# A change to a kernel

A Trainium2 kernel in raw Bass. Each change is traced through the code before it is run; then its result is given, and at the end why.

## The inputs

From the reference program:

~~~python
D_MODEL = 2048
BATCH = 1
SEQ = 256
DEPTH = 1
MIX_WIDTH = D_MODEL
DIFF_WIDTH = MIX_WIDTH // 2
MLA_WIDTH = MIX_WIDTH - DIFF_WIDTH
DIFF_HEAD_DIM = 64
DIFF_V_DIM = 2 * DIFF_HEAD_DIM
DIFF_HEADS = DIFF_WIDTH // DIFF_V_DIM
DIFF_ROT_DIM = DIFF_HEAD_DIM // 4
ROPE_THETA = 500000.0
LAMBDA_INIT_STD = 0.1
MLA_V_DIM = 128
MLA_HEADS = MLA_WIDTH // MLA_V_DIM
MLA_NOPE_DIM = 128
MLA_ROPE_DIM = 64
MLA_ROPE_THETA = 10000.0
Q_LORA_RANK = D_MODEL // 4
KV_LORA_RANK = D_MODEL // 8
D_FF = 4 * D_MODEL
Q_BLOCK = 128
NORM_EPS = 1e-6
N_MOD = 6
DIFF_Q_COLS = DIFF_HEADS * 2 * DIFF_HEAD_DIM
DIFF_K_COLS = DIFF_HEADS * 2 * DIFF_HEAD_DIM
DIFF_V_COLS = DIFF_HEADS * DIFF_V_DIM
IN_COLS = DIFF_Q_COLS + DIFF_K_COLS + DIFF_V_COLS + Q_LORA_RANK + KV_LORA_RANK + MLA_ROPE_DIM
HEAD_DIM = 128
MOBA_HEADS = 8
MOBA_BLOCK = 256
MOBA_TOPK = 3
DSA_HEADS = 8
IDX_HEADS = 16
IDX_DIM = 64
DSA_TOPK_MAX = 256
D_FF_2 = 4 * D_MODEL
ROPE_THETA_2 = 10000.0
Q_CHUNK = 32
RMS_EPS = 1e-6
def setup_inputs(seed=0):
    out = dict(first_inputs(seed))
    for name, value in second_inputs(seed + 1).items():
        if name != "x":
            out[name + "_2"] = value
    return out
def setup_inputs(seed=0):
    import zlib
    import numpy as np
    out = dict(_drawn_inputs(seed))
    spreads = {}
    factors = {'g_norm_mix': 5.476,
     'lambda_q1': 3.966,
     'lambda_k1': 5.527,
     'lambda_q2': 8.0,
     'lambda_k2': 8.0,
     'g_diff_sub': 4.765,
     'g_q_a': 8.0,
     'g_kv_a': 6.742,
     'g_norm_ffn': 2.827,
     'g_pre_mix_2': 2.905,
     'g_post_mix_2': 16.339,
     'g_pre_ffn_2': 49.662,
     'g_post_ffn_2': 89.151}
    for name, (base, spread) in spreads.items():
        noise = np.random.default_rng([zlib.crc32(name.encode()), seed]).standard_normal(out[name].shape)
        drawn = base * np.exp(spread * noise) if base else spread * noise
        out[name] = __import__('jax').numpy.asarray(drawn.astype(out[name].dtype))
    for name, factor in factors.items():
        out[name] = (out[name] * factor).astype(out[name].dtype)
    return out
~~~

## The kernel

This version passes the check below. Parts that the changes do not touch are left out, as marked.

~~~python
from contextlib import ExitStack
import numpy as np
import concourse.bass as bass
from concourse import mybir
ALU = mybir.AluOpType
ACT = mybir.ActivationFunctionType
AX = mybir.AxisListType
F32 = mybir.dt.float32
F32R = mybir.dt.float32r
I32 = mybir.dt.int32
P = 128
D = 2048
S = 256
QT = S // P
KT = D // P
# ... lines 16 to 19 left out
Q_RANK, KV_RANK = D // 4, D // 8
FF = 4 * D
QUARTERS = FF // D
# ... lines 23 to 31 left out
NC = 512
CHUNK = CK * NC
FULL, HALF = KT // CK, KT // CK // 2
RAW, SPLIT = 4, 4
MIDDLE = 4
START = 4
ADA = 2
# ... lines 39 to 44 stand in the diff
              ("qb", 4, 4 * (Q_RANK // P // CK)), ("kvb", 4, 4), ("out1", 8, 4 * FULL), ("ff1", 8 * QUARTERS, 8 * FULL * QUARTERS),
              ("qk2a", 4, 4 * FULL), ("v2a", 2, 2 * FULL), ("qi2", 2, 2 * FULL), ("ki2", 1, FULL),
              ("qk2b", 4, 4 * FULL), ("v2b", 2, 2 * FULL), ("gates", 8, 8 * FULL), ("moba", 4, 4 * HALF), ("dsa", 4, 4 * HALF), ("o2", 4, 4 * FULL),
              ("ff2", 8 * QUARTERS, 8 * FULL * QUARTERS)]
    first, chunk, group = {}, 0, 0
    for name, groups, chunks in phases:
        first[name] = (chunk, group)
        chunk, group = chunk + chunks, group + groups
    first["end"] = (chunk, group)
    return first
def constants():
    def turn(dim, half, width=P):
        m = np.zeros((P, P), np.float32)
        for j in range(P):
            r = j % dim
            if r < half:
                m[j + half, j] = -1.0
            elif r < 2 * half:
                m[j - half, j] = 1.0
# ... lines 64 to 77 left out
    parts = [("ident", np.eye(P)), ("ones", np.ones((P, P))), ("turn64", turn(64, 32)),
# ... lines 79 to 88 left out
    return np.ascontiguousarray(np.concatenate([m for _, m in parts], 1).astype(np.float32)), at
# ... lines 90 to 102 left out
def build(nc, A, out, at):
# ... lines 104 to 108 left out
    w_ada = [flat("w_ada"), flat("w_ada_2")]
# ... lines 110 to 113 left out
    with ctx:
        def sb(name, shape, dt=F32):
            return ctx.enter_context(nc.sbuf_tensor(name, shape, dt))
        def sem(name):
            return ctx.enter_context(nc.semaphore(name))
# ... lines 119 to 129 left out
        silu = sb("silu", [P, 3 * KT])
# ... lines 131 to 138 left out
        with nc.sbuf_tensor("proj", [P, 56, S], F32) as proj:
# ... lines 140 to 142 left out
        ps = ctx.enter_context(nc.psum_tensor("ps", [P, 8, 512], F32))
# ... lines 144 to 146 left out
        ident, ones = const("ident"), const("ones")
# ... lines 148 to 158 left out
        pair_tiles = [[ada_ring[0][:, :], ada_ring[1][:, :]], [work[:, 0, :], work[:, 1, :]],
# ... lines 160 to 178 left out
        DQ, DK, DV, QL, KL, KPE, VM, QN, QR, KN = 0, 8, 16, 24, 28, 52, 24, 32, 40, 44
# ... lines 180 to 184 left out
        consts_landed, x_landed, out_stored = sem("consts_landed"), sem("x_landed"), sem("out_stored")
        raw_landed = [sem(f"raw_landed{i}") for i in range(RAW)]
        start_landed = [sem(f"start_landed{i}") for i in range(START)]
        ada_landed = [sem(f"ada_landed{i}") for i in range(ADA)]
        hi_ready, lo_ready, weights_used = sem("hi_ready"), sem("lo_ready"), sem("weights_used")
        group_out = sem("group_out")
        squared, ff_hi, gate_exp, gate_plus, gated = (sem(n) for n in ("squared", "ff_hi", "gate_exp", "gate_plus", "gated"))
        relued = sem("relued")
        ada_used, acc_cleared, seg_reduced, mod_ready = (sem(n) for n in ("ada_used", "acc_cleared", "seg_reduced", "mod_ready"))
        wide_ready, rows_summed, rows_copied = sem("wide_ready"), sem("rows_summed"), sem("rows_copied")
        SUMMED = {seg: k + 1 for k, seg in enumerate((4, 5, 6, 7, 8, 9, 10, 11))}
        SUM_BANK = {4: 5, 5: 4, 6: 5, 7: 6, 8: 6, 9: 4, 10: 6, 11: 4}
        TURN_BANK = {4: 7, 5: 7, 6: 4, 7: 5, 8: 7, 9: 4, 10: 7, 11: 7}
        SUM_ROWS = {4: proj[:, 8:10, :], 8: proj[:, 48:50, :], 9: work[:, 0, 0:NC], 10: work[:, 0, 0:NC], 11: work[:, 2, 0:NC]}
        SUM_ROWS.update({5 + k: proj[:, 48 + 2 * k:50 + 2 * k, :] for k in range(3)})
        SUM_ROWS = {seg: v if seg in (9, 10, 11) else v.rearrange("p a n -> p (a n)") for seg, v in SUM_ROWS.items()}
        scale_tiles = ([ada_ring[u][:, :] for u in range(2)]
                      + [proj[:, 8 + 4 * k:12 + 4 * k, :].rearrange("p t n -> p (t n)") for k in range(4)])
        scale_landed = [sem(f"scale_landed{i}") for i in range(6)]
        pair_landed = [sem(f"pair_landed{i}") for i in range(PAIRS)]
        vecs_turned, vecs_ready, silu_exp = (sem(n) for n in ("vecs_turned", "vecs_ready", "silu_exp"))
        lam_exp_in, lam_exp, lam_row, lam_spread, lam_ready = (sem(n) for n in ("lam_exp_in", "lam_exp", "lam_row", "lam_spread", "lam_ready"))
        pos_ready, pos_spread, pos_copied, pool_step, angle_ready, sin_ready = (
            sem(n) for n in ("pos_ready", "pos_spread", "pos_copied", "pool_step", "angle_ready", "sin_ready"))
        x_turned, x_ready = sem("x_turned"), sem("x_ready")
        dve_link = sem("dve_link")
        sq_ready, sq_added, sum_spread, normed, n_hi, acts_ready = (
            sem(n) for n in ("sq_ready", "sq_added", "sum_spread", "normed", "n_hi", "acts_ready"))
        mean_ready, root_taken = sem("mean_ready"), sem("root_taken")
        rows_block, turned_block, mods_block = sem("rows_block"), sem("turned_block"), sem("mods_block")
        y_cleared = sem("y_cleared")
        stat_copied = sem("stat_copied")
        stat_ready, stat_read, rs_diagonal, rs_spread = (sem(n) for n in ("stat_ready", "stat_read", "rs_diagonal", "rs_spread"))
        x_updated = sem("x_updated")
        shift_step, shift_roped = sem("shift_step"), sem("shift_roped")
        turned, rope_step, roped, scored, masked, row_max, neg_max, exp_done, inv_sum, second_scaled, probs_ready = (
            sem(n) for n in ("turned", "rope_step", "roped", "scored", "masked", "row_max", "neg_max", "exp_done",
                             "inv_sum", "second_scaled", "probs_ready"))
        p_turned, pT_ready, pv_done, o_stored = (sem(n) for n in ("p_turned", "pT_ready", "pv_done", "o_stored"))
        dn_sq, dn_sum, dn_diagonal, dn_spread, dn_normed, dn_hi = (
            sem(n) for n in ("dn_sq", "dn_sum", "dn_diagonal", "dn_spread", "dn_normed", "dn_hi"))
        o_hi, o_split = sem("o_hi"), sem("o_split")
        wi_turned, wi_copied, ix_scored, ix_relu, ix_summed = (
            sem(n) for n in ("wi_turned", "wi_copied", "ix_scored", "ix_relu", "ix_summed"))
        y_turned, y_copied = sem("y_turned"), sem("y_copied")
        PARTS = {first[p][0] + c: k for p, k in (("kvlat", 2), ("qb", 4), ("ki2", 2)) for c in range(FULL)}
# ... lines 231 to 238 stand in the diff
        KINDS = {"diff": (0, 4), "mla": (4, 2), "moba": (6, 2), "dsa": (8, 2)}
        SCALE = {"diff": DIFF_DH ** -0.5, "mla": (MLA_NOPE + MLA_ROPE) ** -0.5, "moba": P ** -0.5, "dsa": P ** -0.5}
        def mla_banks(i, t):
            b = 4 + 2 * ((i + t) % 2)
# ... lines 243 to 288 left out
        norm_at = {name: i for i, (name, _) in enumerate(NORMS)}
        block = ctx.enter_context(nc.Block())
        @block.sync
        def _(sp):
            def load(dst, src):
                sp.dma_start(dst, src).then_inc(consts_landed, 16)
# ... lines 295 to 305 left out
            sp.dma_start(xtok(), A["x"][0].rearrange("(t p) d -> p t d", p=P)).then_inc(x_landed, 16)
            def start_slot(n, src):
                if n >= START:
                    sp.wait_ge(ada_used, ADA * (n - START + 1))
                sp.dma_start(start_ring[n % START].rearrange("p (t n) -> p t n", n=src.shape[2]), src).then_inc(start_landed[n % START], 16)
            def scale_tile(k):
                start_slot(k, w_ada[0][k * P:(k + 1) * P, D:2 * D].rearrange("(t p) n -> p t n", p=P))
            def shift_tile(b, m):
                rows = w_ada[0][2 * P * m:2 * P * (m + 1), b * 2 * NC:(b + 1) * 2 * NC]
                start_slot(KT + 8 * b + m, rows.rearrange("(t p) n -> p t n", p=P))
            def chunk(n, d, *parts):
                if n >= RAW:
                    sp.wait_ge(lo_ready, n - RAW + 1 + d)
                for dst, src in parts:
# ... lines 320 to 336 stand in the diff
                    sp.wait_ge(pv_done, 4)
                else:
                    sp.wait_ge(ada_used, ADA * 4 * KT + m - 5)
                sp.dma_start(scale_tiles[m % 6], w_ada[0][k * P:(k + 1) * P, 4 * D + u * half:4 * D + (u + 1) * half])\
                    .then_inc(scale_landed[m % 6], 16)
            def slot(n, width=NC):
                return raw[n % RAW][:, 0:CK * width].rearrange("p (t n) -> p t n", n=width)
            def groups(n0, d, w, col, per, t0=0):
                for u in range(2):
                    for c in range(per):
                        n = n0 + u * per + c
                        chunk(n, d, (slot(n), w[:, bass.ds(t0 + CK * c, CK), bass.ds(col + u * NC, NC)]))
            def loop(phase, w, col, pairs, per=FULL):
                n0 = first[phase][0]
                with sp.Fori(0, pairs) as i:
                    groups(n0, i * (2 * per), w, i * (2 * NC) + col, per)
            w = tiled["w_in"]
            def start_chunk(n):
                b, (c, g) = n // PER_BLOCK, block_chunks[n % PER_BLOCK]
                k = 8 * b + CK * c
                chunk(n, 0, (slot(n), w[:, k:k + CK, g * NC:(g + 1) * NC]))
# ... lines 358 to 361 left out
            for j in range(PER_BLOCK):
# ... lines 363 to 367 left out
            for j in range(PER_BLOCK):
                start_chunk(PER_BLOCK + j)
            for c in range(FULL):
                n = FIRST + c
                chunk(n, 0, (slot(n), w[:, CK * c:CK * c + CK, OPEN * NC:(OPEN + 1) * NC]))
            groups(first["v1"][0], 0, w, 4 * NC, FULL)
            for c in range(FULL):
                n = first["qlat"][0] + c
                chunk(n, 0, (slot(n), w[:, CK * c:CK * c + CK, 6 * NC:7 * NC]))
            for c in range(FULL):
                n = first["kvlat"][0] + c
                rows = w[:, CK * c:CK * c + CK, 7 * NC:7 * NC + 320]
# ... lines 380 to 388 left out
            for c in range(4):
                n = first["kvb"][0] + c
                chunk(n, 0, (slot(n), tiled["w_kv_b"][:, :, c * NC:(c + 1) * NC]))
            for p, (g, q, c) in enumerate(OUT1):
                n = first["out1"][0] + p
                chunk(n, 0, (slot(n), tiled["w_out"][:, CK * c:CK * c + CK, q * NC:(q + 1) * NC]))
# ... lines 395 to 419 left out
            for q in range(4):
                sp.wait_ge(y_copied, QT * (q + 1))
                sp.dma_start(out[0][:, q * NC:(q + 1) * NC].rearrange("(t p) n -> p t n", p=P), out_tok[:, :, q * NC:(q + 1) * NC])\
                    .then_inc(out_stored, 16)
            sp.wait_ge(out_stored, 16 * 4)
        N_CONSTS = 16 * (1 + sum(len(r) for r in VEC_ROWS) + 4 + 1)
        @block.gpsimd
        def _(pool):
            step = [0]
            def segment(n0, w, seg):
                half = D // ADA
                def tile(k, d):
                    for u in range(ADA):
                        pool.wait_ge(ada_used, ADA * (k - 1) + u + 1 + d * ADA)
# ... lines 434 to 468 left out
            for s in range(5, 2 * N_MOD):
                if s == 5:
# ... lines 471 to 473 left out
                    pool.wait_ge(ada_used, ADA * KT * 5)
# ... lines 475 to 482 left out
        def _(act):
            def split_chunk(n, d=0):
# ... lines 485 to 487 left out
                if n >= SPLIT:
                    act.wait_ge(weights_used, n - SPLIT + 1 + d)
                nc.scalar.activation(hi[n % SPLIT][:, :], raw[n % RAW][:, :], ACT.Copy).then_inc(hi_ready, 1)
            def group(n, g, per=FULL, d=0, dg=0, kind="plain", up=0, dup=0, tile=None, batches={}, after={}):
                for c in range(per):
                    split_chunk(n + c + SPLIT, d)
                    if c in after:
                        after[c]()
                    if c in batches:
                        index_relu(batches[c])
                if kind == "up":
                    act.wait_ge(acts_ready, split_done["ffn" if up < 4 * QUARTERS else "preffn"])
                    act.wait_ge(squared, up + 1 + dup)
                    nc.scalar.activation(f_acts[:, tile, 0:S], cross[:, :, :], ACT.Copy).then_inc(ff_hi, 1)
                if kind == "gate":
                    act.wait_ge(weights_used, n + per + d)
                    act.wait_ge(group_out, g)
                    nc.scalar.activation(cross[:, :, :], out_banks(g), ACT.Exp, scale=-1.0).then_inc(gate_exp, 1)
# ... lines 506 to 560 left out
            nc.scalar.activation(silu[:, 0:2 * KT], vecs[:, c0:c0 + 2 * KT], ACT.Exp, scale=-1.0).then_inc(silu_exp, 1)
# ... lines 562 to 572 left out
            def copy_rows(seg):
                act.wait_ge(ada_used, ADA * KT * (seg + 1))
                act.wait_ge(turned_block, BLOCKS + 1) if seg == 2 else act.wait_ge(seg_reduced, seg - 2)
                nc.scalar.activation(mod_rows, ps[:, 6, :], ACT.Copy).then_inc(rows_copied, 1)
            def copy_block(i):
                act.wait_ge(ada_used, ADA * (KT + 8 * i))
# ... lines 579 to 588 left out
            for b in range(BLOCKS):
                n0 = PER_BLOCK * b
# ... lines 591 to 595 left out
                act.wait_ge(mods_block, b + 2)
# ... lines 597 to 600 left out
                for j in range(4, PER_BLOCK - (b == 0)):
                    split_chunk(n0 + j)
            for j in range(SPLIT):
                split_chunk(FIRST + j)
            act.wait_ge(angle_ready, 1)
            nc.scalar.activation(tables[:, :, :], tables[:, :, :], ACT.Sin).then_inc(sin_ready, 1)
            group(FIRST, OPEN)
# ... lines 608 to 618 left out
            def diff_store(i):
                act.wait_ge(pv_done, i + 1)
                nc.scalar.activation(proj[:, DQ + 2 * i:DQ + 2 * i + 2, :], ps[:, 7, :].rearrange("p (j n) -> p j n", n=S), ACT.Copy)\
                    .then_inc(o_stored, 1)
            def diff_step(i, extra={}):
                def at_1():
                    if i > 0:
                        diff_store(i - 1)
                    diff_exp(i, 0)
                hooks = {1: at_1, 4: lambda: diff_exp(i, 1), 5: lambda: diff_pT_copy(i, 0), 7: lambda: diff_pT_copy(i, 1)}
                hooks.update(extra)
                return hooks
            def copy_sums(*segs):
                for seg in segs:
                    act.wait_ge(rows_summed, SUMMED[seg])
                    nc.scalar.activation(SUM_ROWS[seg], ps[:, SUM_BANK[seg], :], ACT.Copy).then_inc(rows_copied, 1)
            def query_latent():
# ... lines 636 to 642 stand in the diff
            def key_latent():
                act.wait_ge(group_out, first["qb"][1])
                square("kvlat", 0, proj[:, KL:KL + 2, :])
            def last_diff():
                diff_store(3)
                copy_rows(3)
            def head_squares():
                act.wait_ge(o_stored, 4)
                for h in range(2):
                    nc.scalar.activation(work[:, h, :], proj[:, DQ + 4 * h:DQ + 4 * h + 4, :], ACT.Square).then_inc(dn_sq, 1)
# ... lines 653 to 738 left out
                        group(n0 + (8 * e + u) * FULL, g0 + 8 * e + u, kind="up", up=up0 + 4 * e + u, tile=slice(4 * u, 4 * u + 4),
                              after={} if u else {2: lambda: copy_sums(5, 6, 7)})
# ... lines 741 to 798 left out
        def _(dve):
# ... lines 800 to 811 left out
            def ada(u, n, place, d=0, dcol=None):
                col = n % KT + KT * (n // KT >= N_MOD)
                col = silu[:, bass.ds((d if dcol is None else dcol) + col, 1)]
                part = work[:, bass.ds(place + u, 1), :]
                dve.wait_ge(ada_landed[u], 16 * (n - 5 * KT + 1) + d * 16)
                dve.wait_ge(ada_used, ADA * (n - 1) + u + 1 + d * ADA)
                V.scalar_tensor_tensor(part, ada_ring[u][:, :].unsqueeze(1), col, part, ALU.mult, ALU.add).then_inc(ada_used, 1)
# ... lines 819 to 823 left out
            def finish_row(seg):
                dve.wait_ge(seg_reduced, seg - 1)
                b = VEC["b_ada"] + seg * KT
                V.tensor_tensor(mods[:, seg * KT:(seg + 1) * KT].rearrange("p (j c) -> p j c", c=4),
                                ps[:, TURN_BANK.get(seg, 7), :].rearrange("p (c j n) -> p n j c", c=4, j=4)[:, 0],
                                vecs[:, b:b + KT].rearrange("p (j c) -> p j c", c=4), ALU.add).then_inc(mod_ready, 1)
            def group(n, g, per=FULL, d=0, dg=0, tiles=4, adas=(), out=None, middle=None, batches={}, after={}, out_first=False):
                halves = ADA * len(adas)
                for c in range(per):
                    if not (out_first and c == per - 1):
                        split_chunk(n + c + SPLIT, d)
                    for h in range(c * halves // per, (c + 1) * halves // per):
                        ada(h % ADA, *adas[h // ADA])
                    if middle is not None and c == MIDDLE + 1:
                        middle()
                    if c in after:
                        after[c]()
                    if c - 1 in batches:
                        index_sum(batches[c - 1])
                dve.wait_ge(weights_used, n + per + d)
                out(out_banks(g, tiles))
                if out_first:
                    split_chunk(n + per - 1 + SPLIT, d)
# ... lines 847 to 869 left out
            def down(tile):
                def run(left):
                    V.tensor_tensor(y[:, tile, :], y[:, tile, :], left, ALU.add).then_inc(group_out, 1)
                return run
            def gates(tile, k):
                def run(left):
                    dve.wait_ge(gate_exp, k + 1)
                    V.tensor_scalar(cross[:, :, :], cross[:, :, :], 1.0, None, ALU.add).then_inc(gate_plus, 1)
# ... lines 878 to 884 left out
            def add_gated(tile, other, k):
                def run(left):
# ... lines 887 to 889 left out
                    V.tensor_tensor(proj[:, tile, :], proj[:, tile, :], cross[:, :, :], ALU.add).then_inc(group_out, 1)
# ... lines 891 to 893 left out
            def add_squares(name, q):
                dve.wait_ge(sq_ready, piece0[name] + q + 1)
                if q:
                    if adds0[name] + q > 1:
                        dve.wait_ge(sq_added, adds0[name] + q - 1)
                    V.tensor_tensor(sq_sum, sq_sum, sq_piece[q % 2][:, :, :], ALU.add).then_inc(sq_added, 1)
# ... lines 900 to 903 left out
            def inverse_root(total, share, dst, mean, tmp):
                roots[0] += 1
                V.tensor_scalar(mean, total, share, EPS, ALU.mult, ALU.add).then_inc(mean_ready, 1)
# ... lines 907 to 949 left out
            cos_m, sin_m, cos_d, sin_d = (tables[:, k, :] for k in range(4))
            cos128, sin128, cos64, sin64 = (const(n) for n in ("cos128", "sin128", "cos64", "sin64"))
            ropes = [0]
            def rope(x, cos, sin, bank=4):
                k, n = ropes[0], x.shape[1]
                ropes[0] += 1
                rot = ps[:, bank:bank + (n + 1) // 2, :].rearrange("p b (j n) -> p (b j) n", n=S)[:, 0:n, :]
                dve.wait_ge(turned, k + 1)
                V.tensor_tensor(cross[:, 0:n, :], rot, spread(sin, n), ALU.mult).then_inc(rope_step, 1)
                V.tensor_tensor(x, x, spread(cos, n), ALU.mult).then_inc(rope_step, 1)
                dve.wait_ge(rope_step, 2 * k + 2)
                V.tensor_tensor(x, x, cross[:, 0:n, :], ALU.add).then_inc(roped, 1)
                dve.wait_ge(roped, k + 1)
            shifts = [0]
            def rope_shifted(x, cos, sin, half):
                n = x.shape[1]
                shifts[0] += 1
                for a in range(0, P, 2 * half):
                    low, high = slice(a, a + half), slice(a + half, a + 2 * half)
# ... lines 969 to 974 left out
                V.tensor_tensor(x, x, cross[:, 0:n, :], ALU.add).then_inc(shift_roped, 1)
# ... lines 976 to 982 left out
            V.tensor_reduce(lam_work[0:1, 128:130], lam_work[0:1, 0:128].rearrange("p (a n) -> p a n", a=2), AX.X, ALU.add).then_inc(lam_exp_in, 1)
            dve.wait_ge(silu_exp, 1)
            dve.wait_ge(vecs_ready, 1)
            link(V.tensor_scalar(silu[:, 0:2 * KT], silu[:, 0:2 * KT], 1.0, None, ALU.add))
            link(V.reciprocal(silu[:, 0:2 * KT], silu[:, 0:2 * KT]))
            link(V.tensor_tensor(silu[:, 0:2 * KT], silu[:, 0:2 * KT], vecs[:, VEC["c"]:VEC["c"] + 2 * KT], ALU.mult))
            link(V.tensor_copy(silu[:, 2 * KT:3 * KT], silu[:, KT:2 * KT]))
            V.tensor_copy(silu_wide[:, :, :], silu[:, 0:KT].unsqueeze(2).to_broadcast([P, KT, 32])).then_inc(wide_ready, 1)
            dve.wait_ge(lam_exp, 1)
            link(V.tensor_tensor(lam_work[0:1, 132:133], lam_work[0:1, 131:132], lam_work[0:1, 130:131], ALU.subtract))
            V.tensor_scalar(lam_work[0:1, 133:134], lam_work[0:1, 132:133], -LAMBDA_INIT, None, ALU.add).then_inc(lam_row, 1)
# ... lines 994 to 1000 left out
            def finish_block(i):
# ... lines 1002 to 1004 left out
                if i == 0:
                    ins = V.tensor_tensor(mods[:, at:at + n].rearrange("p (j c) -> p j c", c=4),
                                          ps[:, 6, :].rearrange("p (c j n) -> p n j c", c=4, j=4)[:, 0],
                                          bias.rearrange("p (j c) -> p j c", c=4), ALU.add)
                else:
                    ins = V.tensor_tensor(mods[:, at:at + n], ps[:, 7, 0:n], bias, ALU.add)
                ins.then_inc(mods_block, 1)
                dve.wait_ge(mods_block, i + 1)
# ... lines 1013 to 1019 left out
                        last.then_inc(normed, 1)
            def block_low(b, c):
                dve.wait_ge(n_hi, split0["mix"] + 4 * b + c + 1)
                for t in range(CK * c, CK * c + CK):
                    k = 8 * b + t
# ... lines 1025 to 1030 stand in the diff
            for b in range(BLOCKS):
                n0 = PER_BLOCK * b
                finish_block(b + 1)
                for c in range(4):
                    split_chunk(n0 + c)
# ... lines 1036 to 1051 stand in the diff
                V.tensor_reduce(small[:, t, 0, :], s, AX.X, ALU.max).then_inc(row_max, 1)
                dve.wait_ge(row_max, 2 * i + t + 1)
                V.tensor_scalar(small[:, t, 1, :], small[:, t, 0, :], -SCALE["diff"], None, ALU.mult).then_inc(neg_max, 1)
            def diff_probs(i, t):
                dve.wait_ge(exp_done, 2 * i + t + 1)
# ... lines 1057 to 1064 left out
                for j in (0, 1):
                    last = V.scalar_tensor_tensor(scores[t][:, j, :], scores[t][:, j, :], small[:, t, 0, j:j + 1],
                                                  scores[t][:, j + 2, :], ALU.mult, ALU.add)
                last.then_inc(probs_ready, 1)
            def diff_step(i, extra={}):
                def at_3():
                    if 3 in extra:
                        extra[3]()
                    diff_max(i, 1)
                hooks = {c: f for c, f in extra.items() if c != 3}
                hooks.update({0: lambda: diff_max(i, 0), 2: lambda: diff_probs(i, 0), 3: at_3, 5: lambda: diff_probs(i, 1)})
                return hooks
            def rope_keys(h):
                return lambda: rope(proj[:, DK + 4 + 2 * h:DK + 6 + 2 * h, :], cos_d, sin_d, 7)
            dve.wait_ge(lam_ready, 1)
            n0, g0 = first["v1"]
            group(n0, g0, out=values(vtok(DV)[:, :, 0:NC]), after=diff_step(0, {1: rope_keys(0), 3: rope_keys(1)}))
            group(n0 + FULL, g0 + 1, out=values(vtok(DV)[:, :, NC:2 * NC]), after=diff_step(1, {3: lambda: finish_row(2)}))
            group(*first["qlat"], out=plain(proj[:, QL:QL + 4, :]), after=diff_step(2))
# ... lines 1084 to 1086 left out
            group(*first["kvlat"], tiles=3, out=kv_latent, after=diff_step(3, {
# ... lines 1088 to 1093 left out
            def key_low():
                latent_low("kvlat", 2, kv_norm_tmp, 12)
                rope(proj[:, KPE:KPE + 1, :], cos_m, sin_m, 6)
# ... lines 1097 to 1105 left out
            def head_norm():
                for h in range(2):
                    dve.wait_ge(dn_spread, h + 1)
                    V.scalar_tensor_tensor(work[:, 4 + h, :], proj[:, DQ + 4 * h:DQ + 4 * h + 4, :].rearrange("p j n -> p (j n)"), gain[:, 0:1],
# ... lines 1110 to 1116 left out
            def scale_ada(m):
                n, u = 4 * KT + m // 2, m % 2
                tile, col, part = scale_tiles[m % 6], silu[:, m // 2:m // 2 + 1], work[:, u, :]
                dve.wait_ge(scale_landed[m % 6], 16 * (m // 6 + 1))
                dve.wait_ge(ada_used, ADA * (n - 1) + u + 1)
                if m < 2:
                    V.tensor_scalar(part, tile, col, None, ALU.mult).then_inc(ada_used, 1)
                else:
                    V.scalar_tensor_tensor(part, tile, col, part, ALU.mult, ALU.add).then_inc(ada_used, 1)
# ... lines 1126 to 1167 left out
            def step_max(i, t):
# ... lines 1169 to 1173 left out
                V.tensor_tensor(scores[t][:, :, 0:k], step_banks(i, t).rearrange("p b (j n) -> p (b j) n", n=S)[:, :, 0:k], spread(mask, 4), ALU.add).then_inc(masked, 1)
# ... lines 1175 to 1308 left out
            index = [tables[:, t, :] for t in range(QT)]
            def index_sum(b):
# ... lines 1311 to 1313 left out
                for j in range(4):
# ... lines 1315 to 1317 left out
                    V.scalar_tensor_tensor(score, index_relued[b % 2][:, j, 0:reach(t)], wi[:, t, h:h + 1], score,
                                           ALU.mult, ALU.add).then_inc(ix_summed, 1)
# ... lines 1320 to 1376 left out
            def post_cols(g, seg, k):
                link(V.tensor_tensor(cols[:, k, :], mods[:, seg * KT:(seg + 1) * KT], vecs[:, VEC[g]:VEC[g] + KT], ALU.mult))
# ... lines 1379 to 1384 left out
            def post(name, bank):
                dve.wait_ge(stat_ready, stat_at[name] + 1)
                inverse_root(stat_cols[:, 0:QT], 1.0 / D, tok(0), tok(1), tok(2))
                spread_root(tok(0))
                dve.wait_ge(rs_spread, spreads[0])
                for q in range(4):
                    tile = slice(4 * q, 4 * q + 4)
                    link(V.tensor_tensor(y[:, tile, :], y[:, tile, :], spread(ps[:, bank, 0:S], 4), ALU.mult))
                    V.tensor_tensor(xT[:, tile, :], xT[:, tile, :], y[:, tile, :], ALU.add).then_inc(x_updated, 1)
# ... lines 1394 to 1408 left out
            inverse_root(stat_cols[:, 0:QT], 1.0 / D, tok(0), tok(1), tok(2))
# ... lines 1410 to 1424 left out
            def down_after(q):
                hooks = {4: lambda: scale_piece("postffn", g0 + 8 * e + 4 + q - 1, q - 1, 5)} if q else {}
                if q == 1:
                    hooks[0] = last_segment
                return hooks
# ... lines 1430 to 1436 stand in the diff
            def free(g, dg=0):
                if g >= 2:
                    pe.wait_ge(group_out, g - 1 + dg)
            def product(h, l, right, out, start, stop):
                M(out, h, right[:, 0:S], start=start, stop=False)
                M(out, h, right[:, S:2 * S], start=False, stop=False)
                return M(out, l, right[:, 0:S], start=False, stop=stop)
            def group(n, g, per=FULL, d=0, dg=0, src=acts, tile0=0, width=NC, places=(0, 1, 2, 3), fresh=None, middle=None, batches={},
                      pairs=False, after={}):
                free(g, dg)
                out = out_banks(g)
                for c in range(per):
                    slot = (n + c) % SPLIT
                    pe.wait_ge(lo_ready, n + c + 1 + d)
                    h = hi[slot][:, 0:CK * width].rearrange("p (t n) -> p t n", n=width)
                    l = lo[slot][:, 0:CK * width].rearrange("p (t n) -> p t n", n=width)
                    for t in range(CK):
                        k = CK * c + t
                        if fresh and k in fresh:
                            pe.wait_ge(*fresh[k])
                        for j, at in enumerate(places):
                            js = slice(j * P, min((j + 1) * P, width))
                            last = product(h[:, t, js], l[:, t, js], src[:, tile0 + k, :], out[0:js.stop - js.start, at, :],
                                           k == 0 and at % 2 == 0, k == CK * per - 1 and (at % 2 == 1 or at + 1 not in places))
                    last.then_inc(weights_used, 1)
                    if middle is not None and c == MIDDLE:
                        middle()
                    if c in batches:
                        index_batch(batches[c])
                    if c in after:
                        after[c]()
                    if pairs and n + c in pair_after:
                        pair(pair_after[n + c])
            def normed_pieces(name):
                return {a: (acts_ready, split0[name] + q + 1) for q, (a, b) in enumerate(pieces_of(name))}
            def value_product(out, k, hw, lw, start, stop):
                for t in range(QT):
                    xh, xl = acts[:, k, t * P:(t + 1) * P], acts[:, k, S + t * P:S + (t + 1) * P]
                    M(out(t), xh, hw, start=start, stop=False)
                    M(out(t), xh, lw, start=False, stop=False)
                    last = M(out(t), xl, hw, start=False, stop=stop)
                return last
            def value_group(n, g, middle=None, batches={}, pairs=False, after={}):
                free(g)
                for c in range(FULL):
                    slot = (n + c) % SPLIT
                    pe.wait_ge(lo_ready, n + c + 1)
                    h = hi[slot][:, :].rearrange("p (t n) -> p t n", n=NC)
                    l = lo[slot][:, :].rearrange("p (t n) -> p t n", n=NC)
                    for t in range(CK):
                        k = CK * c + t
                        last = value_product(lambda q: ps[:, 2 * (g % 2) + q, :], k, h[:, t, :], l[:, t, :], k == 0, k == KT - 1)
                    last.then_inc(weights_used, 1)
                    if middle is not None and c == MIDDLE:
                        middle()
                    if c in batches:
                        index_batch(batches[c])
                    if c in after:
                        after[c]()
                    if pairs and n + c in pair_after:
                        pair(pair_after[n + c])
# ... lines 1498 to 1503 left out
            def turn(matrix, x, g, bank=4):
                k, n = turns[0], x.shape[1]
                turns[0] += 1
                if k > 0:
                    pe.wait_ge(roped, k)
# ... lines 1509 to 1513 left out
            def sum_rows(seg, acc):
                pe.wait_ge(ada_used, ADA * KT * (seg + 1))
# ... lines 1516 to 1518 left out
            def turn_sums(*segs, ready=None):
                pe.wait_ge(rows_copied, 2 + SUMMED[segs[-1]])
# ... lines 1521 to 1543 left out
            M(ps[:, 1, 0:S], ones[0:1, :], pos_f, start=True, stop=True).then_inc(pos_spread, 1)
            pe.wait_ge(lam_row, 1)
            M(ps[:, 2, 0:1], ones[0:1, :], lam_work[0:1, 133:134], start=True, stop=True).then_inc(lam_spread, 1)
# ... lines 1547 to 1557 left out
            def scale_tile(k):
                pe.wait_ge(start_landed[k % START], 16 * (k // START + 1))
                for j in range(4):
                    last = M(ps[32 * j:32 * j + 32, 6, :], silu_wide[:, k, :], start_ring[k % START][:, j * NC:(j + 1) * NC],
                             start=k == 0, stop=k == KT - 1)
                last.then_inc(ada_used, ADA)
            def shift_tile(b, m):
                n = KT + 8 * b + m
                pe.wait_ge(start_landed[n % START], 16 * (n // START + 1))
                if b and m == 0:
                    pe.wait_ge(mods_block, 2)
                for j in range(4):
                    last = M(ps[32 * j:32 * j + 32, 7, :], silu_wide[:, 2 * m + j // 2, :], start_ring[n % START][:, j * NC:(j + 1) * NC],
                             start=m == 0, stop=m == 7)
                last.then_inc(ada_used, ADA)
            def turn_block(i):
# ... lines 1574 to 1577 left out
                else:
                    for c in range(8):
                        last = M(ps[:, 7, c:c + 1], block_rows[1][:, c % 4 * P:(c % 4 + 1) * P], const("pick_half")[:, c // 4:c // 4 + 1],
                                 start=c == 0, stop=c == 7)
                last.then_inc(turned_block, 1)
            def start_chunk(n):
                b, (c, g) = n // PER_BLOCK, block_chunks[n % PER_BLOCK]
# ... lines 1585 to 1587 left out
                h = hi[n % SPLIT][:, :].rearrange("p (t n) -> p t n", n=NC)
                l = lo[n % SPLIT][:, :].rearrange("p (t n) -> p t n", n=NC)
# ... lines 1590 to 1595 left out
                last.then_inc(weights_used, 1)
            def turn_rows(seg):
                pe.wait_ge(rows_copied, seg - 1)
                pe.wait_ge(mods_block, BLOCKS + 1) if seg == 2 else pe.wait_ge(mod_ready, seg - 2)
                for c in range(4):
# ... lines 1601 to 1614 stand in the diff
                    spread_sum("mix")
            for m in range(8):
                shift_tile(0, m)
                if m == 1:
                    turn_block(0)
            turn_block(1)
            for j in range(PER_BLOCK):
# ... lines 1622 to 1624 left out
                if j == PER_BLOCK - 2:
                    turn_block(2)
            for n in range(PER_BLOCK, FIRST):
                start_chunk(n)
                if n in pair_after:
                    pair(pair_after[n])
            group(FIRST, OPEN, pairs=True,
                  after={3 * g: lambda g=g: turn("turn_diff", proj[:, DQ + 4 * g:DQ + 4 * g + 4, :], OPEN - 1) for g in range(OPEN)})
            def diff_scores(i, t):
                if t == 0:
                    pe.wait_ge(roped, 3 if i < 2 else 5)
# ... lines 1636 to 1639 left out
                for j in range(4):
                    r, tile = slice(DIFF_DH * (j % 2), DIFF_DH * (j % 2 + 1)), 2 * i + j // 2
                    last = M(ps[:, 4 + j % 2, (j // 2) * S:(j // 2 + 1) * S], proj[r, DQ + tile, t * P:(t + 1) * P], proj[r, DK + tile, :],
# ... lines 1643 to 1650 left out
            def diff_values(i):
                pe.wait_ge(pT_ready, 2 * i + 2)
                pe.wait_ge(group_out, first["v1"][1] + 1 + i // 2)
                for j in range(2):
                    for kt in range(QT):
                        last = M(ps[:, 7, j * S:(j + 1) * S], vtok(DV)[:, kt, (2 * i + j) * P:(2 * i + j + 1) * P], diff_pT[:, kt, j, :],
                                 start=kt == 0, stop=kt == QT - 1)
                last.then_inc(pv_done, 1)
            def diff_step(i, extra={}, free_7=None):
                def at_0():
                    if i > 0:
                        diff_values(i - 1)
                    diff_scores(i, 0)
                def at_3():
                    if 3 in extra:
                        extra[3]()
                    diff_scores(i, 1)
                def at_4():
                    if i > 0:
                        pe.wait_ge(o_stored, i)
                    if free_7:
                        pe.wait_ge(*free_7)
                    diff_turn(i, 0)
                hooks = {c: f for c, f in extra.items() if c != 3}
                hooks.update({0: at_0, 3: at_3, 4: at_4, 6: lambda: diff_turn(i, 1)})
                return hooks
            def turn_keys(h):
                return lambda: turn("turn_diff", proj[:, DK + 4 + 2 * h:DK + 6 + 2 * h, :], first["v1"][1] - 1, 7)
            def rows_2():
                pe.wait_ge(o_stored, 1)
                turn_rows(2)
            def query_sum():
# ... lines 1683 to 1689 stand in the diff
            def key_sum():
                pe.wait_ge(probs_ready, 8)
                spread_sum("kvlat", 5)
            def key_turn():
                pe.wait_ge(rows_copied, 2)
                turn("turn64", proj[:, KPE:KPE + 1, :], first["qb"][1] - 1, 6)
            def head_sums():
                for h in range(2):
                    pe.wait_ge(dn_sq, h + 1)
                    for c in range(HEADS * QT // 2):
                        at = h * HEADS * QT // 2 + c
                        last = M(ps[:, 4, at:at + 1], work[:, h, c * P:(c + 1) * P], ones[:, 0:1], start=True, stop=True)
# ... lines 1702 to 1705 left out
            def head_spread():
                pe.wait_ge(mod_ready, 2)
                pe.wait_ge(roped, 6)
                for h in range(2):
                    pe.wait_ge(dn_diagonal, h + 1)
                    for b in range(2):
                        last = M(ps[:, 4 + 2 * h + b, :], ones, work[:, 2 + h, b * 512:(b + 1) * 512], start=True, stop=True)
# ... lines 1713 to 1720 left out
            for c in range(4):
                free(g0 + c)
                slot = (n0 + c) % SPLIT
# ... lines 1724 to 1730 left out
                for q in range(QT):
                    o = out[:, 2 + q, :].rearrange("p (h n) -> p h n", n=P)
                    for t in range(2):
                        xh, xl = acts[:, 12 + t, q * P:(q + 1) * P], acts[:, 12 + t, S + q * P:S + (q + 1) * P]
                        M(o, xh, h[:, t, :, 1, :], start=t == 0, stop=False)
                        M(o, xh, l[:, t, :, 1, :], start=False, stop=False)
                        last = M(o, xl, h[:, t, :, 1, :], start=False, stop=t == 1)
# ... lines 1738 to 1742 left out
            def piece_stats(name, q):
                pe.wait_ge(sq_ready, piece0[name] + q + 1)
                for j in range(4):
                    left = pair_wide[:, 4 * q + j, :] if name == "final" else ones[:, 0:32]
                    last = M(ps[32 * j:32 * j + 32, 4, 0:S], left, stat_piece[q][:, j, :], start=q == 0, stop=q == 3)
# ... lines 1748 to 1785 left out
            pe.wait_ge(roped, 7)
# ... lines 1787 to 1814 left out
            def step_scores(i, t):
                if i == 0:
                    pe.wait_ge(shift_roped, 8 + 2 + 1)
                    pe.wait_ge(ix_relu, BATCHES)
                    if t:
                        pe.wait_ge(rows_copied, 2 + SUMMED[9])
# ... lines 1821 to 1855 left out
            def spread_root(out):
                spreads[0] += 1
                pe.wait_ge(rs_diagonal, spreads[0])
                M(out, ones, diagonal.rearrange("p t n -> p (t n)"), start=True, stop=True).then_inc(rs_spread, 1)
# ... lines 1860 to 1896 left out
            def index_batch(b):
# ... lines 1898 to 1902 left out
                for j in range(4):
# ... lines 1904 to 1906 left out
                    last = M(ps[:, 6 + j % 2, at:at + reach(t)], proj[r, QI + h // 2, t * P:(t + 1) * P], tables[r, 3, 0:reach(t)],
                             start=True, stop=True)
                last.then_inc(ix_scored, 1)
            def rotated_groups(phase, phase_v, q0, fresh=None, start=None, batches=lambda g: {}, after={}):
# ... lines 1911 to 1915 left out
                for u in range(2):
                    value_group(n1 + FULL * u, g1 + u, batches=batches(4 + u))
# ... lines 1918 to 1945 left out
            sum_rows(10, 2)
            for q in range(4):
                piece_stats("preffn", q)
                if q == 0:
# ... lines 1950 to 1956 stand in the diff
            piece_stats("postffn", 3)
            gather_stats("postffn")
            spread_root(ps[:, 7, 0:S])
            for q in range(4):
# ... lines 1961 to 1965 left out
_INS = ["x", "c", "positions", "w_ada", "b_ada", "g_norm_mix", "w_in", "lambda_q1", "lambda_k1", "lambda_q2", "lambda_k2",
# ... lines 1967 to 1969 left out
def kernel(**inputs):
# ... lines 1971 to 1980 left out
    out = nc.dram_tensor("out", (1, S, D), F32, kind="ExternalOutput").ap()
# ... lines 1982 to 1984 left out
~~~

## The check

Each version is built for the chip and then run in the instruction-level simulator with its race detector on. The run must end, and the outputs must be finite and agree with the reference within bounds. A version can fail by a data race, a semaphore race, a deadlock, NaN or inf, wrong values, a read of memory that it has not written, or a refusal by the build. The simulator fills memory that was never written with NaN and refuses most reads of bytes that still belong to an earlier tile.

## Change 1, to the kernel above

~~~diff
--- before.py
+++ after.py
@@ -39,6 +39,9 @@
 OPEN = 3
 BLOCKS = 2
 PAIRS, EARLY, LEAD = 3, 2, 3
+HALVES = 14
+MOVED = HALVES // ADA
+RING = 3
 N_MOD = 6
 def plan():
     phases = [("qk1", 4, 4 * FULL), ("v1", 2, 2 * FULL), ("qlat", 1, FULL), ("kvlat", 1, FULL),
@@ -231,8 +234,13 @@
         FIRST = OPEN * FULL
         PER_BLOCK = FIRST // BLOCKS
         block_chunks = [(c, g) for c in range(FULL // BLOCKS) for g in range(OPEN)]
-        pair_after = {(PER_BLOCK + 5 * p // 4 if p < KT else FIRST + 12 + 26 * (p - KT) // 15): p for p in range(2 * KT)}
+        pair_after = {(PER_BLOCK + 20 * p // 8 if p < KT - MOVED else 37 + 25 * (p - KT + MOVED) // 15): p for p in range(2 * KT - MOVED)}
         tile_after = {j: j - 2 for j in range(2, 10)}
+        half_lo = (16, 17, 18, 19, 20, 21, 22, 23, 24, 29, 30, 32, 33, 35)
+        half_sum = [proj[:, 16 + 4 * u:20 + 4 * u, :].rearrange("p t n -> p (t n)") for u in range(ADA)]
+        half_tiles = [proj[:, 24 + 4 * i:28 + 4 * i, :].rearrange("p t n -> p (t n)") for i in range(RING)]
+        half_landed = [sem(f"half_landed{i}") for i in range(RING)]
+        half_used = sem("half_used")
         def landed(n):
             return 16 * sum(PARTS.get(m, 1) for m in range(n % RAW, n + 1, RAW))
         PLACE = (0, 2, 1, 3)
@@ -320,17 +328,28 @@
                     sp.dma_start(dst, src).then_inc(raw_landed[n % RAW], 16)
                 if n - LEAD in pair_after and pair_after[n - LEAD] >= EARLY:
                     ada_pair(pair_after[n - LEAD])
+                if n - 1 in half_lo:
+                    ada_half(half_lo.index(n - 1))
+            def ada_half(h):
+                k, u, half = h // ADA, h % ADA, D // ADA
+                if h < RING:
+                    sp.wait_ge(ada_used, ADA * 2 * KT)
+                else:
+                    sp.wait_ge(half_used, h - RING + 1)
+                sp.dma_start(half_tiles[h % RING], w_ada[0][k * P:(k + 1) * P, 2 * D + u * half:2 * D + (u + 1) * half])\
+                    .then_inc(half_landed[h % RING], 16)
             def ada_pair(p):
                 if p >= PAIRS - 1:
-                    sp.wait_ge(ada_used, ADA * (2 * KT + p - PAIRS + 1))
-                seg, k, half = 2 + p // KT, p % KT, D // ADA
+                    last = p - PAIRS + 1
+                    sp.wait_ge(ada_used, ADA * (2 * KT + last + (MOVED if last > KT - MOVED else 0)))
+                seg, k, half = 2 + (p + MOVED) // KT, (p + MOVED) % KT, D // ADA
                 for u in range(2):
                     sp.dma_start(pair_tiles[p % PAIRS][u], w_ada[0][k * P:(k + 1) * P, seg * D + u * half:seg * D + (u + 1) * half])\
                         .then_inc(pair_landed[p % PAIRS], 16)
             def scale_half(m):
                 k, u, half = m // 2, m % 2, D // ADA
                 if m < 2:
-                    sp.wait_ge(ada_used, ADA * (4 * KT - 1))
+                    sp.wait_ge(ada_used, ADA * 4 * KT)
                 elif m < 4:
                     sp.wait_ge(scored, 8)
                 elif m < 6:
@@ -636,7 +655,7 @@
                 act.wait_ge(group_out, first["kvlat"][1])
                 square("qlat", 0, proj[:, QL:QL + 4, :])
             n0, g0 = first["v1"]
-            group(n0, g0, after=diff_step(0, {0: lambda: copy_rows(2)}))
+            group(n0, g0, after=diff_step(0, {2: lambda: copy_rows(2)}))
             group(n0 + FULL, g0 + 1, after=diff_step(1))
             group(*first["qlat"], after=diff_step(2))
             group(*first["kvlat"], after=diff_step(3, {0: query_latent, 3: norm_root, 6: lambda: norm_split("qlat", 8)}))
@@ -1025,6 +1044,15 @@
                     last = V.scalar_tensor_tensor(acts[:, k, S:2 * S], block_tmp[:, t, :], mod(0, k),
                                                   acts[:, k, 0:S].bitcast(F32), ALU.add, ALU.subtract)
                 last.then_inc(acts_ready, 1)
+            def ada_half(h):
+                u = h % ADA
+                tile, col, part = half_tiles[h % RING], silu[:, h // ADA:h // ADA + 1], half_sum[u]
+                dve.wait_ge(half_landed[h % RING], 16 * (h // RING + 1))
+                if h < ADA:
+                    V.tensor_scalar(part, tile, col, None, ALU.mult).then_inc(half_used, 1)
+                else:
+                    dve.wait_ge(half_used, h - 1)
+                    V.scalar_tensor_tensor(part, tile, col, part, ALU.mult, ALU.add).then_inc(half_used, 1)
             finish_block(0)
             scale_cols(0, "g_norm_mix", 1)
             block_normed(0)
@@ -1036,16 +1064,25 @@
                     block_low(b, c)
                 for j in range(4, PER_BLOCK):
                     split_chunk(n0 + j)
+                    if n0 + j in half_lo:
+                        ada_half(half_lo.index(n0 + j))
                     if b == 0 and j == 7:
                         block_normed(1)
             split_chunk(FIRST)
+            ada_half(half_lo.index(FIRST))
             for g in range(OPEN):
                 split_chunk(FIRST + g + 1)
                 dve.wait_ge(weights_used, FIRST - OPEN + g + 1)
                 plain(proj[:, DQ + 4 * g:DQ + 4 * g + 4, :])(ps[:, 2 * g:2 * g + 2, :].rearrange("p b (j n) -> p (b j) n", n=S))
             dve.wait_ge(sin_ready, 1)
+            def rope_or_half(c):
+                if c % 3 == 0:
+                    g = c // 3
+                    rope(proj[:, DQ + 4 * g:DQ + 4 * g + 4, :], cos_d, sin_d)
+                if FIRST + SPLIT + c in half_lo:
+                    ada_half(half_lo.index(FIRST + SPLIT + c))
             group(FIRST, OPEN, out=plain(proj[:, DQ + 4 * OPEN:DQ + 4 * OPEN + 4, :]),
-                  after={3 * g: lambda g=g: rope(proj[:, DQ + 4 * g:DQ + 4 * g + 4, :], cos_d, sin_d) for g in range(OPEN)})
+                  after={c: lambda c=c: rope_or_half(c) for c in range(FULL)})
             def diff_max(i, t):
                 dve.wait_ge(scored, 2 * i + t + 1)
                 s = ps[:, 4:6, :].rearrange("p b (j n) -> p (b j) n", n=S)
@@ -1430,7 +1467,7 @@
             squared_groups("ff2", "postffn", 8 * e + 4, lambda q: (), lambda q: down(slice(4 * q, 4 * q + 4)), down_after)
             scale_piece("postffn", g0 + 8 * e + 7, 3, 5)
             post("postffn", 7)
-        LOOP_PAD = 64
+        LOOP_PAD = 144
         @block.tensor
         def _(pe):
             M = nc.tensor.matmul
@@ -1601,14 +1638,21 @@
                     last = nc.tensor.transpose(ps[:, 7, c * P:(c + 1) * P], mod_rows[:, c * P:(c + 1) * P], ident)
                 last.then_inc(seg_reduced, 1)
             def pair(p):
-                seg, k = 2 + p // KT, p % KT
+                seg, k = 2 + (p + MOVED) // KT, (p + MOVED) % KT
                 pe.wait_ge(pair_landed[p % PAIRS], 32 * (p // PAIRS + 1))
+                if p == 0:
+                    pe.wait_ge(mods_block, BLOCKS + 1)
                 if k == 0:
-                    pe.wait_ge(mods_block, BLOCKS + 1) if seg == 2 else pe.wait_ge(rows_copied, seg - 2)
+                    pe.wait_ge(rows_copied, seg - 2)
                 for j in range(4):
                     last = M(ps[32 * j:32 * j + 32, 6, :], silu_wide[:, k, :],
-                             pair_tiles[p % PAIRS][j // 2][:, (j % 2) * NC:(j % 2 + 1) * NC], start=k == 0, stop=k == KT - 1)
+                             pair_tiles[p % PAIRS][j // 2][:, (j % 2) * NC:(j % 2 + 1) * NC], start=p == 0 or k == 0, stop=seg == 3 and k == KT - 1)
                 last.then_inc(ada_used, ADA)
+            def sum_halves():
+                pe.wait_ge(half_used, HALVES)
+                for j in range(4):
+                    last = M(ps[32 * j:32 * j + 32, 6, :], ones[:, 0:32], half_sum[j // 2][:, (j % 2) * NC:(j % 2 + 1) * NC], start=False, stop=True)
+                last.then_inc(ada_used, HALVES)
             for k in range(KT):
                 scale_tile(k)
                 if k == 6:
@@ -1683,7 +1727,7 @@
                 pe.wait_ge(o_stored, 3)
                 spread_sum("qlat", 7)
             n0, g0 = first["v1"]
-            value_group(n0, g0, pairs=True, after=diff_step(0, {1: turn_keys(0), 3: turn_keys(1)}, (roped, 5)))
+            value_group(n0, g0, pairs=True, after=diff_step(0, {1: turn_keys(0), 2: sum_halves, 3: turn_keys(1)}, (roped, 5)))
             value_group(n0 + FULL, g0 + 1, pairs=True, after=diff_step(1, {2: rows_2}, (mod_ready, 1)))
             group(*first["qlat"], pairs=True, after=diff_step(2))
             group(*first["kvlat"], width=384, places=(0, 1, 2), pairs=True, after=diff_step(3, {2: query_sum}, (mean_ready, 2)))
@@ -1950,7 +1994,7 @@
                     turn_sums(10)
             gather_stats("preffn")
             spread_root(ps[:, 5, S:2 * S])
-            for _ in range(2 * LOOP_PAD):
+            for _ in range(LOOP_PAD):
                 pe.wait_ge(consts_landed, N_CONSTS)
             feed_forward("ff2", "preffn", lambda q: {4: lambda: piece_stats("postffn", q - 1)} if q
                          else {3: lambda: sum_rows(11, 0), 6: lambda: turn_sums(11)})
~~~

### Trace

1. The hunks, in the diff's order.
 - Constants: `HALVES = 14`, `MOVED = 7`, `RING = 3`.
 - Plan: new `pair_after` over 25 pairs. `half_lo` has 14 chunk numbers. `half_sum` is proj rows 16..23 and `half_tiles` is proj rows 24..35. Four new semaphores.
 - SP: `ada_half` is issued after chunk L+1. `ada_pair` has a new wait and a shifted index. `scale_half` waits for `ADA * 4 * KT`.
 - ACT: `copy_rows(2)` moves from hook 0 to hook 2 of the first v1 group.
 - DVE: `ada_half`, called after some `split_chunk`s, and `rope_or_half`.
 - PE: `pair` start/stop flags and waits, new `sum_halves` on bank 6, called in v1 hook 2.
 - `LOOP_PAD` becomes 144, and one loop takes it without the factor 2.

2. Sizes. KT=16, and hooks up to 7 give FULL=8, CK=2. FIRST=24, PER_BLOCK=12, v1 starts at chunk 32, qlat at 48, kvlat at 56, qb at 64. `pair_after` for p=0..8 gives 12,14,17,19,22,24,27,29,32. For p=9..24 it gives 37,38,40,42,43,45,47,48,50,52,53,55,57,58,60,62. All keys are distinct, so no pair is lost.

3. Is every row tile of segments 2 and 3 covered once? `(p + MOVED) // KT` gives seg 2 with k=7..15 for p=0..8, and seg 3 with k=0..15 for p=9..24. The halves give k=h//2=0..6 with u=h%2. Together these are 16 tiles for each segment.

4. Is the arithmetic of the halves equal to the matmul it replaces? DVE builds part[p,n] = sum over k of silu[p,k]·W[128k+p, n], and `ones[:, 0:32]` sums the partitions into 32 equal rows. `half_sum[j // 2]` with column `(j % 2) * NC` matches the pair's column split. The operands are 128 partitions, N=512, one bank per output, output partitions 32j. Legal.

5. Flags on bank 6. `start=p == 0 or k == 0` is true at p=0 and p=9, and `sum_halves` has start False. Each j writes its own quadrant, so no j clears another; the Trainium skill's PSUM page says a start clears the bank only on the quadrants written. Does anything else open bank 6 between chunks 12 and 34? The start chunks drain `ps[:, 2 * g:2 * g + 2]`, banks 0..5. The turns of DQ use 4..5, `diff_scores` uses 4 + j % 2, `turn_keys` uses 7, and the v1 group uses `2 * (g % 2) + q`, banks 0..1. `diff_turn` is left out, but its `free_7` guard points at bank 7, and it first runs at c=4, after `sum_halves`. Closed on the printed lines.

6. Count of `ada_used`. Scale and shift tiles give 64. Pairs 0..8 bring 82, `sum_halves` adds 14 for 96, pairs 9..24 add 32 for 128. `copy_rows(2)` waits for 96 = ADA·KT·3. Can 96 arrive without the halves? That needs pair 9, which waits `rows_copied` 1, itself the output of `copy_rows(2)`. No. `copy_rows(3)` waits for 128, met after pair 24.

7. SP `ada_pair` reuse. Slot p%3 was read by pair p-3, so `last = p-2` pairs must be done. p=11: last=9, 82, pairs 0..8. p=12: last=10, 64+20+14=98, which is pair 9 after the halves. p=24: last=22, 122, pair 21. Correct on both sides of the switch.

8. `scale_half(0)` writes ada_ring, pair slot 0. The last user of slot 0 is now p=24 (24%3=0), so 128 is needed where 126 served p=30 before. Can this deadlock? Pair 24's DMA is issued with chunk 65. If `scale_half(0)` stood on SP before chunk 65, the wait would never end; after it, the wait ends when PE passes chunk 62. The call lies in left-out lines, so this stays an open risk rather than a finding.

9. Landing of halves. h=0: DVE uses it after chunk 16's low split; SP issues it after chunk 17, which waits lo_ready 14. A middle trip, h=8: used after chunk 24; SP chunk 25 waits lo_ready 22, `ada_pair(4)` waits 68 (pair 1, chunk 14), the half waits half_used 6. The last, h=13: used after chunk 35; SP chunk 36 waits lo_ready 33 and half_used 11. DVE has already done each. No cycle. `half_landed` counts: h=13, slot 1, 16·5=80, five loads h=1,4,7,10,13; each reload follows the use of the former, so one DMA per semaphore is in flight.

10. DVE order of h: chunks 16..23 give h 0..7, `half_lo.index(FIRST)` gives 8, and c=1,2,4,5,7 of the FIRST group give chunks 29,30,32,33,35, h 9..13. Ropes stay at c=0,3,6. `dve.wait_ge(half_used, h - 1)` means half h-2 has finished, the previous writer of the same `half_sum`. The Trainium skill's VectorE page says the DRAIN alone does not make this safe, and here the wait stands.

11. PE hook order: pair 8 at chunk 32, `sum_halves` after chunk 34, pair 9 after chunk 37. Does PE block something that DVE needs for h=13? DVE's c=7 split of chunk 35 needs ACT's split, which needs weights_used 32 (chunk 31). DVE is not behind chunk 34, so half_used reaches 14. ACT reaches hook 2 after weights_used 35, incremented before `sum_halves`, and its earlier `diff_exp(0, 0)` hangs only on hook 0 of PE and DVE. Pair 9 then gets rows_copied. Closed.

12. Who else touches proj 16..35? Rows 16..23 receive V after `dve.wait_ge(weights_used, n + per + d)` = 40, while PE read the sums before chunk 35; the TensorE page says matmuls complete in program order. Rows 24..27 receive QL at the end of qlat. Earlier users: `scale_tiles` take 8..23 only after scored 8 and pv_done 4. The first three loads wait `ada_used` 64, past every shift tile, which fits a start ring there. `half_sum` is written only after such a load. The places of start_ring, pair slot 2 and `block_tmp` are left out. If block_tmp were in rows 24..35, SP's lo_ready 14 would not cover `block_low(1, 3)`; nothing printed places it there.

13. `turn_rows(2)` still waits rows_copied 1, in the second v1 group's hook 2, after the move. `copy_rows(2)` still waits turned_block 3. Hook 2 collides with no key on ACT (1,4,5,7) or PE (0,3,4,6).

14. `pair(0)` waits mods_block 3, as seg 2's first pair did. `LOOP_PAD` waits are on consts_landed, already at its final value; only their number changes.

15. No printed line fails. The riskiest new access is PE's read of `half_sum`, closed by `pe.wait_ge(half_used, HALVES)` before and the weights_used wait of V's copy after. Left-out risks are the position of `scale_half(0)` and aliases in proj 24..35. The forecast is a pass.

Verdict before the run: it passes the check (chance of passing: 77 in 100).

### Result

The version passed the check.

## Why change 1 passed

A near version failed with a data race:

~~~text
RaceCondition: Single-core race (core 0)
WRITE(ada_ring0) without proper synchronization with prior op WRITE(ada_ring0) that updates pair_landed0 to 272, but this WRITE only waited on pair_landed0 >= 256. Both are SDMA packets (numbered per (queue, engine) ring, over the whole run, in the order their producers registered them): prior is packets on HWDGE queue of SP (qSPDynamicHW) engines 0,1,2,3,4,5,6,7,8,9,10,11,12,13,14,15 (#195 on engine 0); current is packets on HWDGE queue of SP (qSPDynamicHW) engines 0,1,2,3,4,5,6,7,8,9,10,11,12,13,14,15 (#213 on engine 0): same ring (engine 0), but no packet from #195 up to (not including) #21 [cut]
[cut]
~~~

From that version to this one:

~~~diff
--- before.py
+++ after.py
@@ -350,5 +350,5 @@
                 k, u, half = m // 2, m % 2, D // ADA
                 if m < 2:
-                    sp.wait_ge(ada_used, ADA * (4 * KT - 1))
+                    sp.wait_ge(ada_used, ADA * 4 * KT)
                 elif m < 4:
                     sp.wait_ge(scored, 8)
@@ -1468,5 +1468,5 @@
             scale_piece("postffn", g0 + 8 * e + 7, 3, 5)
             post("postffn", 7)
-        LOOP_PAD = 64
+        LOOP_PAD = 144
         @block.tensor
         def _(pe):
@@ -1995,5 +1995,5 @@
             gather_stats("preffn")
             spread_root(ps[:, 5, S:2 * S])
-            for _ in range(2 * LOOP_PAD):
+            for _ in range(LOOP_PAD):
                 pe.wait_ge(consts_landed, N_CONSTS)
             feed_forward("ff2", "preffn", lambda q: {4: lambda: piece_stats("postffn", q - 1)} if q
~~~

The place most easily broken is the handover of `ada_ring` from the pairs to `scale_half`. `scale_tiles[0]` and `scale_tiles[1]` are `ada_ring`, the buffers that `pair_tiles[0]` also names. Pairs now run p=0..24, and 24 % 3 = 0, so the last pair uses those buffers.

`ada_used` is 64 after the scale and shift tiles, 82 after pair 8, 96 after `sum_halves`, 126 after pair 23 and 128 after pair 24. The line `sp.wait_ge(ada_used, ADA * 4 * KT)` waits for 128. Pair 24's matmuls waited for `pair_landed0` = 32·9 = 288, so its loads have landed and been read.

The near version waited for `ADA * (4 * KT - 1)` = 126. That follows from pair 23 and reaches back only to pair 21's loads in slot 0, 32·8 = 256. The message says exactly this: the later write to `ada_ring0` had waited for `pair_landed0 >= 256`, while the prior one raises it to 272, the first of pair 24's two transfers. Before the change 126 was enough, because pair 30 was the last in slot 0 and brought the count to 64 + 62 = 126.

The deciding rule comes from the code's counts and the message. The DMA page agrees that one queue does not order two DMAs. The `LOOP_PAD` lines have no part in this message.

On a chip. No chip run of this version is shown, and a pass in the simulator leaves that open.

The trace in hindsight. The forecast was right. Step 12 lists `scale_tiles` under "Earlier users", while the waits it quotes, scored 8 and pv_done 4, put those loads after the halves. Step 8 decided the real risk: it found that pair 24 is the last user of slot 0, that "128 is needed", and why 126 served p=30. Step 15 then named `half_sum` as the riskiest access, although step 8's wait is where the near version broke. The pass settles step 8's doubt over where `scale_half(0)` stands on SP and, in the simulator only, step 12's doubt over aliases in proj 24..35. Steps 5, 11 and 12 rested partly on left-out lines: `diff_turn`, `diff_exp`, and the places of `start_ring` and `block_tmp`.

To carry over. When a change alters how many loads pass through a ring whose buffers are later reused under another name, recompute which load is last in each slot, and the semaphore value that proves that load landed and was read.
